# A change to a kernel

A Trainium2 kernel in raw Bass. Each change is traced through the code before it is run; then its result is given, and at the end why.

## The inputs

From the reference program:

~~~python
D_MODEL = 1024
BATCH = 1
SEQ = 1024
DEPTH = 2
CHUNK = 64
CONV_WIDTH = 512
CONV_GROUPS = 8
CONV_K = 3
RWKV_WIDTH = 512
RWKV_HEAD = 64
RWKV_HEADS = RWKV_WIDTH // RWKV_HEAD
D_DECAY_LORA = 64
D_AAA_LORA = 64
D_GATE_LORA = 128
A_COLS = 3 * CONV_WIDTH
RWKV_COLS = 3 * RWKV_WIDTH + D_DECAY_LORA + D_AAA_LORA + D_GATE_LORA
EVEN_IN_COLS = A_COLS + RWKV_COLS
EVEN_MIX_WIDTH = CONV_WIDTH + RWKV_WIDTH
N_HEADS = 16
N_KV_HEADS = 2
GROUP = N_HEADS // N_KV_HEADS
HEAD_DIM = 64
WINDOW = 128
WINDOW_CHUNKS = WINDOW // CHUNK
BAND = WINDOW_CHUNKS * CHUNK
QKV_COLS = (N_HEADS + 2 * N_KV_HEADS) * HEAD_DIM
D_FF = 4 * D_MODEL
EPS = 1e-6
LNX_EPS = 64e-5
NEG_INF = -1e30
N_EVEN = (DEPTH + 1) // 2
N_ODD = DEPTH // 2
kernel_name = "hybrid_conv_rwkv7_swa_sink_encoder"
_drawn_inputs = setup_inputs
def setup_inputs(seed: int = 0) -> dict:
    key = jax.random.key(seed)
    ks = jax.random.split(key, 32)
    nrm = lambda k, shape, scale: jax.random.normal(k, shape, jnp.float32) * scale
    d = D_MODEL
    return {
        "x": nrm(ks[0], (BATCH, SEQ, d), 1.0),
        "norm_mix": 1.0 + nrm(ks[1], (DEPTH, d), 0.02),
        "norm_mlp": 1.0 + nrm(ks[2], (DEPTH, d), 0.02),
        "mlp_up": nrm(ks[3], (DEPTH, d, D_FF), d ** -0.5),
        "mlp_down": nrm(ks[4], (DEPTH, D_FF, d), D_FF ** -0.5),
        "w_in_ab": nrm(ks[5], (N_EVEN, d, EVEN_IN_COLS), d ** -0.5),
        "conv_w": nrm(ks[6], (N_EVEN, CONV_K, CONV_WIDTH), CONV_K ** -0.5),
        "shift_mu": jax.random.uniform(ks[7], (N_EVEN, RWKV_COLS), jnp.float32),
        "w0": jax.random.uniform(ks[8], (N_EVEN, RWKV_WIDTH), jnp.float32, -3.0, 1.0),
        "w_decay2": nrm(ks[9], (N_EVEN, D_DECAY_LORA, RWKV_WIDTH), 0.5 * D_DECAY_LORA ** -0.5),
        "a0": nrm(ks[10], (N_EVEN, RWKV_WIDTH), 0.1),
        "w_aaa2": nrm(ks[11], (N_EVEN, D_AAA_LORA, RWKV_WIDTH), 0.5 * D_AAA_LORA ** -0.5),
        "w_gate2": nrm(ks[12], (N_EVEN, D_GATE_LORA, RWKV_WIDTH), D_GATE_LORA ** -0.5),
        "k_k": 0.85 + nrm(ks[13], (N_EVEN, RWKV_WIDTH), 0.05),
        "k_a": 1.0 + nrm(ks[14], (N_EVEN, RWKV_WIDTH), 0.05),
        "r_k": nrm(ks[15], (N_EVEN, RWKV_HEADS, RWKV_HEAD), 0.1),
        "lnx_w": 1.0 + nrm(ks[16], (N_EVEN, RWKV_WIDTH), 0.02),
        "lnx_b": nrm(ks[17], (N_EVEN, RWKV_WIDTH), 0.02),
        "w_out_ab": nrm(ks[18], (N_EVEN, EVEN_MIX_WIDTH, d), EVEN_MIX_WIDTH ** -0.5),
        "w_qkv": nrm(ks[19], (N_ODD, d, QKV_COLS), d ** -0.5),
        "q_gain": 1.0 + nrm(ks[20], (N_ODD, HEAD_DIM), 0.02),
        "k_gain": 1.0 + nrm(ks[21], (N_ODD, HEAD_DIM), 0.02),
        "sinks": nrm(ks[22], (N_ODD, N_HEADS), 0.5),
        "w_o": nrm(ks[23], (N_ODD, N_HEADS * HEAD_DIM, d), (N_HEADS * HEAD_DIM) ** -0.5),
    }
def setup_inputs(seed=0):
    import zlib
    import numpy as np
    out = dict(_drawn_inputs(seed))
    spreads = {}
    factors = {'w_decay2': 3.162,
     'a0': 3.376,
     'k_k': 8.0,
     'k_a': 3.184,
     'lnx_w': 8.0,
     'lnx_b': 8.0,
     'q_gain': 8.0,
     'k_gain': 8.0,
     'sinks': 4.662}
    for name, (base, spread) in spreads.items():
        noise = np.random.default_rng([zlib.crc32(name.encode()), seed]).standard_normal(out[name].shape)
        drawn = base * np.exp(spread * noise) if base else spread * noise
        out[name] = __import__('jax').numpy.asarray(drawn.astype(out[name].dtype))
    for name, factor in factors.items():
        out[name] = (out[name] * factor).astype(out[name].dtype)
    return out
~~~

## The kernel

This version passes the check below. Parts that the changes do not touch are left out, as marked.

~~~python
from contextlib import ExitStack
import numpy as np
import concourse.bass as bass
from concourse import mybir
from concourse.alu_op_type import AluOpType as ALU
ACT = mybir.ActivationFunctionType
AXX = mybir.AxisListType.X
F32 = mybir.dt.float32
F32R = mybir.dt.float32r
P = 128
D = 1024
S = 1024
KD = D // P
HALF = 512
NT = S // P
RH = 64
# ... lines 17 to 22 left out
NQ, NKV = 16, 2
WIN = 192
# ... lines 25 to 28 left out
C_END = C_DIST + 2 * WIN
# ... lines 30 to 39 left out
def shape_constants():
    c = np.zeros((P, C_END), np.float32)
    i = np.arange(P)
    row, col = i[:, None], i[None, :]
# ... lines 44 to 48 left out
    row, col = i[:, None] % 32, np.arange(32)[None, :]
# ... lines 50 to 55 left out
    row, col = i[:, None], i[None, :]
    c[:, C_RST:C_RST + 4 * P] = (np.arange(4 * P) % P != 0)[None, :]
    key = np.arange(WIN)[None, :]
    dist = np.abs(row - key + RH).astype(np.float32)
    seen = (key // RH == row // RH) | (key // RH == row // RH + 1)
    c[:, C_DIST:C_DIST + WIN] = np.where(seen, dist, np.float32(1e34))
    first = seen & (key >= RH)
    c[:, C_DIST + WIN:C_END] = np.where(first, dist, np.float32(1e34))
    return c
def hybrid_trunk(nc, x, norm_mix, norm_mlp, mlp_up, mlp_down, w_in_ab, conv_w, shift_mu, w0,
# ... lines 66 to 70 left out
    def at(name, shape, kb, dt=F32):
        return nc.alloc_sbuf_tensor_at(name, [P] + shape, dt, offset=base + int(kb * 1024))
# ... lines 73 to 90 left out
    RKV = at("rkv", [12, S], 120)
# ... lines 92 to 96 left out
    CON = at("constants", [C_END], 189)
    LOR = at("lora_w", [3, 4 * P], 197)
    VT = at("vectors", [96], 203)
    SNK = at("sink_cols", [NQ], 203.375)
    NSNK = at("minus_sinks", [NQ], 203.4375)
    GS = at("decay_ends", [2, 2, 4], 188.90625)
    GSR = at("decay_ends_raw", [2, 4], 188.96875)
    NR = at("key_norms", [2 * NP_], 188.84375)
    VR = at("group_norms", [2 * NP_], 188.875)
# ... lines 106 to 117 left out
    ARBK = at("a_r_b_k_dec", [2, 4, 4, P], 16)
# ... lines 119 to 125 left out
    SQO = at("head_squares", [4, P], 184)
    BON = at("bonus", [2, 4, P], 180)
    SP_ = at("state_in", [4, P], 186)
    GG = at("decay_to_next", [4], 188)
    Q = at("q_then_o", [KD, S], 120)
    K2 = at("k_zero_padded", [NKV, 2, S + RH], 152)
    VP = at("v_padded", [S + 2 * RH], 169.5)
    QR = at("head_roots", [2 * NT], 188.75)
# ... lines 134 to 143 stand in the diff
    with ExitStack() as ctx:
        PS = ctx.enter_context(nc.psum_tensor("ps", [P, 8, HALF], F32))
        def sem(name):
            return ctx.enter_context(nc.semaphore(name))
        w_load = [sem("w_load0"), sem("w_load1")]
        w_hi, w_lo = sem("w_hi_done"), sem("w_lo_done")
        acc_done = sem("acc_done")
        acc_free = [sem("acc_free0"), sem("acc_free1")]
        h_hi, h_lo = sem("h_hi_done"), sem("h_lo_done")
        ident_in, const_in, late_in = sem("ident_in"), sem("const_in"), sem("late_const_in")
        x_in = [sem(f"x_in{j}") for j in range(NT)]
        lora_zero, dist_in = sem("lora_pads_zero"), sem("distances_in")
        vec_t, vec_ok, eps_set = sem("vectors_transposed"), sem("vectors_ready"), sem("eps_set")
        pads_zero, conv_zero, shift_zero = sem("attn_pads_zero"), sem("conv_zero"), sem("shift_zero")
        x_tr, x_ev, x_gain = sem("x_transposed"), sem("x_evacuated"), sem("x_gained")
        block = ctx.enter_context(nc.Block())
        seq = {"act": sem("act_waited"), "pool": sem("pool_waited"), "dve": sem("dve_waited"), "pe": sem("pe_waited")}
        def waited(engine, name):
            engine.sem_inc(seq[name], 1)
        ident = CON[:, C_ID:C_ID + P]
        blk = CON[:, C_BLK:C_BLK + P]
        ones = CON[:, C_ONE:C_ONE + P]
        def vb(row, n=4, m=P):
# ... lines 167 to 169 left out
        def acc(a_slot, half=None):
            return (PS[:, 2 * a_slot:2 * a_slot + 2, :] if half is None
                    else PS[:, 2 * a_slot + half, :])
# ... lines 173 to 180 left out
        def load_unit(sp, slot, u, src, k=8):
            sp.wait_ge(w_lo, u + 1)
            sp.dma_start(WR[:, slot].rearrange("p (k n) -> p k n", k=k), src).then_inc(w_load[slot], 16)
        def split_hi(act, slot, n, need):
            act.wait_ge(w_load[slot], 16 * n + 16)
            act.wait_ge(acc_done, need)
            nc.scalar.copy(WH[:, slot], WR[:, slot]).then_inc(w_hi, 1)
# ... lines 188 to 191 left out
        def load_stage(sp, name, src, units):
            u0, _ = STAGE[name]
            with sp.Fori(0, units // 2) as i:
                for j in range(2):
                    load_unit(sp, j, u0 + 2 * i + j, src[:, :, bass.ds((2 * i + j) * P, P)])
        w_sum, s_hi, s_lo = sem("weight_sums"), sem("weight_sums_hi"), sem("weight_sums_lo")
        def sums_done(engine, group, d):
            engine.wait_ge(w_sum, 16 * group + (16 + 4 * d + 4))
        def load_mlp(sp, l):
            u0, _ = STAGE[f"mlp{l}"]
            with sp.Fori(0, NG) as g:
                for j in range(4):
                    load_unit(sp, j % 2, u0 + 8 * g + j, wup[l][:, :, bass.ds(g * 512 + j * P, P)])
                for d in range(4):
                    src = wdn[l][bass.ds(g, 1)].rearrange("a p k n -> p (a k) n")
                    load_unit(sp, d % 2, u0 + 8 * g + 4 + d, src[:, :, 256 * d:256 * d + 256], k=4)
        def product(t, slot, a_slot, a_half, u, nk, step, off, xh, xl, ready=None, new_unit=True, between=None):
# ... lines 209 to 211 left out
            for k in range(nk):
                if between and k in between:
                    between[k]()
                if ready is not None:
                    t.wait_ge(ready[0], ready[1] + k + 1)
                w_h = WH[:, slot, k * step + off:k * step + off + P]
                w_l = WL[:, slot, k * step + off:k * step + off + P]
                for ww, xx in ((w_h, xh), (w_h, xl), (w_l, xh)):
                    first, last = k == 0 and ww is w_h and xx is xh, k == nk - 1 and ww is w_l
                    for half in range(2):
                        m = nc.tensor.matmul(acc(a_slot, half), ww,
                                             xx[:, k, half * HALF:(half + 1) * HALF],
# ... lines 224 to 232 left out
        class Track:
            def __init__(self, name, steps, start=0):
                self.sem, self.steps, self.next, self.start = sem(name), steps, 0, start
            def done(self, instruction, step):
                assert self.steps[self.next] == step, (self.steps[self.next], step)
                self.next = (self.next + 1) % len(self.steps)
                instruction.then_inc(self.sem, 1)
            def wait(self, engine, chunk, step):
                engine.wait_ge(self.sem, len(self.steps) * chunk + (self.start + self.steps.index(step) + 1))
# ... lines 242 to 245 left out
        dn_pe = Track("down_products", DOWN, start=1)
        dn_dve = Track("down_added", DOWN)
        squares = Track("relu_squared", ["r0", "r1", "r2b", "r2a", "r3b", "r3a"])
        sums_dve = Track("operand_sums", ["t1_0", "t1_1", "t2_0", "t3_0", "t4_0", "t2_1", "t3_1", "t4_1"])
        OPERANDS = ["t1_0", "b11_0", "t1_1", "b11_1", "t2_0", "b22_0", "t3_0", "b21_0", "t4_0",
                    "t2_1", "b22_1", "t3_1", "b21_1", "t4_1"]
        op_hi = Track("operands_hi", OPERANDS)
        op_lo = Track("operands_lo", OPERANDS)
        half_done, half_staged = sem("last_up_half_done"), sem("last_up_half_staged")
        out_tr, out_st, out_dma = sem("out_transposed"), sem("out_staged"), [sem("out_dma0"), sem("out_dma1")]
# ... lines 256 to 287 left out
        def mlp_pe(t, l):
# ... lines 289 to 292 left out
            def up_by_halves(g, j):
# ... lines 294 to 296 left out
                for half in (1, 0):
# ... lines 298 to 303 left out
                    m.then_inc(half_done if half else acc_done, 1)
# ... lines 305 to 376 left out
        sq_pool, sq_last, ss_add = sem("squares_pool"), sem("last_square"), sem("squares_added")
        ss_tok, rms_done, rinv_done = sem("sum_squares_tokens"), sem("rms_done"), sem("rms_inverted")
        rinv_tr, ri_done = sem("rms_inverse_transposed"), sem("rms_inverse_ready")
        x_sq = sem("x_squared")
# ... lines 381 to 401 left out
        q_sq, q_add = sem("next_norm_squares"), sem("next_norm_squares_added")
# ... lines 403 to 466 left out
        def rms_spread(act, n):
            act.wait_ge(rinv_tr, n + 1)
            nc.scalar.copy(RI[:, :], PS[:, 4:6, :].rearrange("p b n -> p (b n)")).then_inc(ri_done, 1)
# ... lines 470 to 500 left out
        def bank(n):
            return PS[:, n, :].rearrange("p (a m) -> p a m", m=P)
        def scale_out(dve, dst, slot):
            nc.vector.tensor_tensor(dst, acc2(slot), RI[:, :], ALU.mult).then_inc(acc_free[slot], 1)
        def h_lo_split(dve, f, k, src, pos=None):
            pos = k if pos is None else pos
            dve.wait_ge(h_hi, 8 * f + pos + 1)
            nc.vector.tensor_tensor(Hl[:, k], src, Hh[:, k].bitcast(F32), ALU.subtract).then_inc(h_lo, 1)
        R = (ST1[:, 0:S], ST2[:, 0:S])
        T0H, T1H = slice(0, HALF), slice(HALF, S)
        def mlp_act(act, l, g, last=False, norm_next=False):
# ... lines 512 to 517 left out
            def sums_hi(d):
                sums_done(act, G, d)
                nc.scalar.copy(WSH[:, d % 2], WSR[:, d % 2]).then_inc(s_hi, 1)
            act.wait_ge(dn_pe.sem, 28 * G + 1)
# ... lines 522 to 565 left out
        def out_copy(act, k):
# ... lines 567 to 569 left out
            nc.scalar.copy(OT[:, j].rearrange("p t n -> p (t n)"), acc2(j)).then_inc(out_st, 1)
# ... lines 571 to 589 left out
        def mlp_dve(dve, l, g, last=False, norm_next=False):
# ... lines 591 to 597 left out
            def lo(dst, src, hi_, step):
                op_hi.wait(dve, G, step)
# ... lines 600 to 603 left out
            def add(step, chunk, half, bank_n, before=None):
                dn_pe.wait(dve, G, step)
# ... lines 606 to 717 left out
        conv_step, conv_done, ya_out = sem("conv_step"), sem("conv_done"), sem("ya_out")
        gl_free = sem("conv_output_left")
        shift_diff, shift_done = sem("shift_diff"), sem("shift_done")
        lora_act = sem("lora_inputs_activated")
        x_out, x_back = sem("x_spilled"), sem("x_back")
        last_half, last_steps = sem("last_in_half_done"), sem("last_in_half_steps")
# ... lines 724 to 780 left out
        def last_shift_first_half(dve):
            dst = RKV[:, 11, 0:HALF]
# ... lines 783 to 786 left out
            nc.vector.tensor_tensor(dst, ST1[:, 0:HALF], ST1[:, 1:HALF + 1], ALU.subtract).then_inc(last_steps, 1)
# ... lines 788 to 794 left out
        def last_shift_second_half(dve):
            dst = RKV[:, 11, HALF:S]
            dve.wait_ge(acc_free[1], 14)
            nc.vector.tensor_tensor(dst, ST1[:, HALF:S], ST1[:, HALF + 1:S + 1], ALU.subtract).then_inc(shift_diff, 1)
# ... lines 799 to 801 left out
        def shift(dve, n, m, slot, half, dst):
            st = (ST0, ST1)[slot]
            dve.wait_ge(acc_done, 2 * half + (slot + 3))
            dve.wait_ge(shift_done, n + 1)
            scale_out(dve, st[:, 1:S + 1], slot)
            dve.wait_ge(acc_free[slot], half + 2)
# ... lines 808 to 813 left out
        two = (0, 1)
# ... lines 815 to 836 left out
        state_zero, blocks_zero = sem("state_zero"), sem("inverse_blocks_zero")
        B_T, B_Y, B_M, B_Z, B_H, B_PREP, B_OUT = 0, 1, (2, 3), 4, 5, 6, 7
        A_, R_, B_, K_ = 0, 1, 2, 3
        TOK_SLOT = {"tok1": (0, B_M[0]), "tok2": (1, B_M[0]), "tok3": (2, B_M[1])}
        def at_start(tile, n):
            return isinstance(tile, int) and tile < n
# ... lines 843 to 846 left out
        def half_rows(i):
            return slice(RH * i, RH * i + RH)
# ... lines 849 to 858 left out
        def first_prep_pe(t):
# ... lines 860 to 885 left out
            for half in two:
# ... lines 887 to 891 left out
                m.then_inc(acc_done if half else last_half, 1)
            t.wait_ge(acc_free[0], 14)
        def first_prep_act(act):
# ... lines 895 to 904 left out
            prep_dve.wait(act, 0, "rcp")
            dst, src = by_head(T6[:, :], NR[:, :])
# ... lines 907 to 911 left out
            prep_act.wait(act, 0, "e1")
# ... lines 913 to 915 left out
        def first_prep_dve(dve, rkv_shift):
# ... lines 917 to 956 left out
            prep_act.wait(dve, 0, "e2")
# ... lines 958 to 964 left out
        def body_pe(t, n):
# ... lines 966 to 987 left out
            def row_products(q, b):
                for j in two:
                    for par in two:
                        rows = half_rows(par)
# ... lines 992 to 995 left out
            def to_tokens(name):
                for p in range(4):
                    src = {"tok1": ARBK[:, s, B_, p], "tok2": ARBK[:, s, K_, p],
# ... lines 999 to 1004 left out
            if inv:
# ... lines 1006 to 1009 left out
                for p in range(4):
                    for q in range(4):
                        for par in two:
                            rows, cols = half_rows(par), quarter(q)
# ... lines 1014 to 1034 left out
            if state:
# ... lines 1036 to 1041 left out
                for p in range(4):
                    MM(bank(B_OUT)[:, p], SP_[:, p], ARBK[:, c % 2, R_, p], start=False, stop=False,
                       skip_group_check=True)
                st_dve.wait(t, c, "u")
                if c < NT - 1:
                    for left, right in ((TOK[:, 1], TOK[:, 2]), (TOK[:, 0], UU)):
                        for h in range(8):
                            m = MM(PS[half_rows(h % 2), B_M[0], RH * (h // 2):RH * (h // 2) + RH],
                                   left[:, RH * h:RH * h + RH], right[:, RH * h:RH * h + RH],
                                   start=right is not UU and h < 2, stop=right is UU,
                                   skip_group_check=True)
# ... lines 1053 to 1153 left out
            if inv:
# ... lines 1155 to 1161 left out
                inv_act.wait(t, n, "half")
# ... lines 1163 to 1179 left out
        def body_act(act, n):
# ... lines 1181 to 1193 left out
            if state:
                st_pe.wait(act, c, "o")
                waited(act, "act")
# ... lines 1197 to 1212 left out
            if prep:
                prep_dve.wait(act, e, "rcp")
                dst, src = by_head(T6[:, :], NR[:, :])
# ... lines 1216 to 1224 left out
            if state:
                out_dve.wait(act, c, "rcp")
                dst, src = by_head(SQO[:, :], VR[:, :])
# ... lines 1228 to 1235 left out
            if prep:
# ... lines 1237 to 1239 left out
                prep_act.wait(act, e, "e1")
# ... lines 1241 to 1265 left out
        def body_dve(dve, n):
# ... lines 1267 to 1284 left out
            def state_step(op, other, waits, steps):
                for par in two:
                    waits(par)
# ... lines 1288 to 1312 left out
            if state and c < NT - 1:
                state_step(ALU.add, lambda par: PS[half_rows(par), B_M[0], 0:4 * RH].rearrange("p (a m) -> p a m", m=RH),
                           lambda par: sums_pe.wait(dve, c, "s"), "s1_")
                next_dve.wait(dve, c, "gg")
                state_step(ALU.mult, lambda par: GG[half_rows(par)].unsqueeze(2).to_broadcast([RH, 4, RH]),
                           lambda par: st_dve.wait(dve, c, f"s1_{par}"), "s2_")
# ... lines 1319 to 1383 left out
            if state:
                out_pe.wait(dve, c, "vt")
                out_dve.done(TT(part(c, 4), part(c, 4), bank(B_OUT), ALU.mult), "m1")
# ... lines 1387 to 1394 left out
            if prep:
# ... lines 1396 to 1398 left out
                prep_act.wait(dve, e, "e2")
# ... lines 1400 to 1409 left out
            if prep:
# ... lines 1411 to 1413 left out
                V.done(TT(BON[:, e % 2], bank(B_PREP), part(e, 8), ALU.mult), "bon")
# ... lines 1415 to 1422 left out
            if state:
                out_pe.wait(dve, c, "gate")
                out_dve.wait(dve, c, "m4")
                out_dve.done(TT(part(c, 0), part(c, 4), bank(B_OUT), ALU.mult), "yb")
# ... lines 1427 to 1445 left out
        ya_back, ya_last = sem("ya_back"), sem("ya_last_back")
        def mixed_source(k):
            return RKV[:, k + 8] if k < 4 else RKV[:, k - 4]
        def mixed_act(act, k):
# ... lines 1450 to 1454 left out
            nc.scalar.copy(Hh[:, k], mixed_source(k)).then_inc(h_hi, 1)
# ... lines 1456 to 1461 left out
        qk_sq, qk_ms, qk_sd, qk_rc, qk_ex, qk_tr, qk_norm = (
            sem("qk_squared"), sem("qk_mean_square"), sem("qk_root"), sem("qk_inverted"), sem("qk_expanded"),
            sem("qk_inverse_transposed"), sem("qk_normed"))
        k2_in, v_tr, v_tok = sem("k2_in"), sem("v_transposed"), sem("v_token_major")
        SQB = (SQ[:, 0:S], ST2[:, 0:S])
        STB = (ST0[:, 0:S], ST1[:, 0:S])
        def qkv_pe(t):
            u0, a0_ = STAGE["qkv"]
            def unit(j, slot, half, between, ready=None):
                product(t, slot, slot, a0_ // 2 + half, u0 + j, 8, P, 0, Hh, Hl, ready=ready, between=between)
            def mean_square(n, slot):
                t.wait_ge(qk_sq, n + 1)
                for tile in range(NT):
                    m = nc.tensor.matmul(PS[:, 4, 2 * tile:2 * tile + 2], SQB[slot][:, tile * P:tile * P + P],
                                         blk[:, 0:P:RH], start=True, stop=True)
                m.then_inc(qk_ms, 1)
            def spread(n, slot):
                t.wait_ge(qk_ex, n + 1)
                t.wait_ge(qk_norm, n + 2)
                for tile in range(NT):
                    m = nc.tensor.transpose(bank(6 + tile // 4)[:, tile % 4],
                                            SQB[slot][:, tile * P:tile * P + P], ident)
# ... lines 1484 to 1488 left out
            unit(0, 0, 0, norm_between(t, "qkv"), ready=(h_lo, 8 * H_FILL["qkv"]))
            unit(1, 1, 0, norm_steps(0, 0))
            with t.Fori(0, 3) as i:
                unit(2 * i + 2, 0, i + 1, norm_steps(2 * i + 1, 1))
                unit(2 * i + 3, 1, i + 1, norm_steps(2 * i + 2, 0))
            unit(8, 0, 4, norm_steps(7, 1))
            def spread_and_scores():
# ... lines 1496 to 1507 stand in the diff
            def inverse_root(n, slot):
                act.wait_ge(qk_norm, n + 1)
                nc.scalar.activation(SQB[slot], STB[slot], ACT.Square).then_inc(qk_sq, 1)
                act.wait_ge(qk_ms, n + 1)
                nc.scalar.activation(QR[:, :], PS[:, 4, 0:2 * NT], ACT.Sqrt, bias=VT[:, 90:91], scale=1.0 / RH)\
                    .then_inc(qk_sd, 1)
                act.wait_ge(qk_rc, n + 1)
                nc.scalar.copy(SQB[slot].rearrange("p (a m) -> p a m", m=RH), QR[:, :].unsqueeze(2).to_broadcast(
                    [P, 2 * NT, RH])).then_inc(qk_ex, 1)
            def step(j, slot, i, n):
# ... lines 1518 to 1520 left out
            step(0, 0, 0, 0)
            step(1, 1, 0, 1)
            with act.Fori(0, 3) as i:
                step(2 * i + 2, 0, i + 1, 2 * i + 2)
                step(2 * i + 3, 1, i + 1, 2 * i + 3)
            act.wait_ge(acc_free[0], a0_ // 2 + 6)
            inverse_root(8, 0)
        def qkv_dve(dve):
            u0, a0_ = STAGE["qkv"]
            def stage(j, slot, n, dst):
                dve.wait_ge(acc_done, a0_ + j + 3)
                dve.wait_ge(qk_norm, n + 1)
                scale_out(dve, dst, slot)
# ... lines 1534 to 1537 left out
            def norm(n, slot, dst):
                invert(n)
                nc.vector.scalar_tensor_tensor(dst, STB[slot], VT[:, V_QS:V_QS + 1], acc_banks67, ALU.mult,
                                               ALU.mult).then_inc(qk_norm, 1)
            def q(n):
                return Q[:, bass.ds(n, 1), :].rearrange("p a n -> p (a n)")
# ... lines 1544 to 1547 left out
            for kv in two:
                rows = slice(RH * kv, RH * kv + RH)
                m = nc.vector.scalar_tensor_tensor(K2[rows, kv, kv, RH:RH + S], STB[0][rows], VT[rows, V_KG:V_KG + 1],
                                                   acc_banks67[rows], ALU.mult, ALU.mult)
# ... lines 1552 to 1554 left out
            norm(1, 1, Q[:, 0])
# ... lines 1556 to 1563 left out
            nc.vector.tensor_scalar(NSNK[:, :], SNK[:, :], -1.0, None, ALU.mult).then_inc(nsnk_ok, 1)
            dve.wait_ge(nsnk_ok, 1)
# ... lines 1566 to 1571 left out
            nc.vector.scalar_tensor_tensor(Q[:, 7], STB[0], VT[:, V_QS:V_QS + 1], acc_banks67, ALU.mult,
                                           ALU.mult).then_inc(qk_norm, 1)
            first_scores_dve(dve, 2)
            dve.wait_ge(acc_done, a0_ + 9 + 3)
            first_scores_dve(dve, 3)
            dve.wait_ge(pads_zero, 3)
            scale_out(dve, VP[:, RH:RH + S], 1)
# ... lines 1579 to 1597 stand in the diff
                return PS[:, 4:6, 0:2 * WIN] if g == 3 else PS[:, 0:2, 0:2 * WIN]
            return PS[:, 2 * (g % 2):2 * (g % 2) + 2, 0:2 * WIN]
        def probs(tile, s, g):
            return PF[g][:, :, :] if at_start(tile, 1) and g < 3 else PP[:, s, 4 * g:4 * g + 4]
        def q_tile(pool, tile, s):
            if not at_start(tile, 2):
                sc_pe.wait(pool, tile - 2, "sc3")
                waited(pool, "pool")
            q_pool.done(nc.gpsimd.tensor_copy(QST[:, s], Q[:, :, bass.ds(tile * P, P)]), "q")
        q_first = sem("first_q_blocks")
        def first_pool(pool):
            pool.wait_ge(acc_done, STAGE["qkv"][1] + 8 + 3)
            pool.wait_ge(qk_norm, 2 + 7)
            nc.gpsimd.tensor_copy(QF[:, 0:6], Q[:, 0:6, 0:P]).then_inc(q_first, 1)
            pool.wait_ge(qk_norm, 2 + 9)
# ... lines 1613 to 1626 stand in the diff
                    t.wait_ge(k2_in, 32)
                    t.wait_ge(q_first, 1)
                    t.wait_ge(acc_free[0], STAGE["qkv"][1] // 2 + 6)
                elif g < 3:
                    sc_dve.wait(t, 0, f"b{g - 1}")
                else:
                    q_pool.wait(t, 0, "q")
                    t.wait_ge(qk_sd, 9)
                q = QF
            else:
                if g == 0:
                    q_pool.wait(t, tile, "q")
                if g >= 2:
                    sc_dve.wait(t, tile, f"b{g - 2}")
                elif at_start(tile, 2):
                    sc_dve.wait(t, 0, ("b2", "b3")[g])
                    if g:
                        t.wait_ge(acc_free[1], STAGE["qkv"][1] // 2 + 6)
                else:
                    sc_dve.wait(t, tile - 1, f"b{g + 2}")
                q = QST[:, s]
            for j in two:
# ... lines 1649 to 1683 stand in the diff
                score_products(t, 1, 1, 0)
                v_transposes(t)
                return
            for g in range(4):
                if new is not None and g < 3:
                    score_products(t, new, s, g + 1)
                if g == 3 and new is not None and not (isinstance(new, int) and new == NT - 1):
                    score_products(t, new + 1, 1 - s, 0)
                if old is not None:
                    probs_transposes(t, old, 1 - s, g)
            if old is not None:
                value_products(t, old, 1 - s)
        def scores_dve(dve, new, s, g):
            hs = slice(4 * g, 4 * g + 4)
            first = C_DIST + WIN if at_start(new, 1) else C_DIST
            sc_pe.wait(dve, new, f"sc{g}")
            if not at_start(new, 2):
                pv_pe.wait(dve, new - 2, f"tb{g}")
            p = probs(new, s, g)
            for j in range(4):
                m = nc.vector.scalar_tensor_tensor(
                    p[:, j], CON[:, first:first + WIN], -slopes[4 * g + j],
                    score_banks(new, g)[:, j // 2, WIN * (j % 2):WIN * (j % 2) + WIN], ALU.mult, ALU.add)
# ... lines 1707 to 1717 left out
        def round_dve(dve, new, old, s):
            o = 1 - s
            if at_start(new, 1):
                return
            for g in range(4):
                hs = slice(4 * g, 4 * g + 4)
                if new is not None:
                    scores_dve(dve, new, s, g)
                if old is not None:
                    if g == 0:
                        if at_start(old, 1):
                            v_tokens_dve(dve)
                        sc_act.wait(dve, old, "sink")
                        pv_dve.done(nc.vector.tensor_tensor(STA[:, o, 4], STA[:, o, 4], STA[:, o, 5], ALU.add), "den")
# ... lines 1732 to 1739 stand in the diff
                            pr, pr, STA[:, o, 4, hs].unsqueeze(2).to_broadcast([P, 4, WIN]),
                            ALU.mult), f"p{g}")
                        if new is None:
                            split_lo(dve, 0, STAGE["wo"][0])
# ... lines 1744 to 1759 stand in the diff
                    for h in range(4 * g, 4 * g + 4):
                        p = probs(new, s, g)[:, h % 4]
                        m = nc.scalar.activation(p, p, ACT.Exp, bias=STA[:, s, 2, h:h + 1],
                                                 accum_out=STA[:, s, 4, h:h + 1])
                    sc_act.done(m, f"e{g}")
                    if g == 3:
                        sc_dve.wait(act, new, "sink")
# ... lines 1767 to 1778 stand in the diff
                return
            if new is not None and not (isinstance(new, int) and new == NT - 1):
                q_tile(pool, new + 1, o)
            if old is not None:
                pv_dve.wait(pool, old, "rcp")
                for g in (1, 2, 3):
                    hs = slice(4 * g, 4 * g + 4)
                    pr = probs(old, o, g)
                    p_pool.done(nc.gpsimd.tensor_tensor(
# ... lines 1788 to 1796 stand in the diff
            one_round(engine, 0, None, 0)
            one_round(engine, 1, 0, 1)
            with engine.Fori(0, (NT - 4) // 2) as i:
                for j in two:
                    one_round(engine, 2 * i + (2 + j), 2 * i + (1 + j), j)
            one_round(engine, NT - 2, NT - 3, 0)
            one_round(engine, NT - 1, NT - 2, 1)
            one_round(engine, None, NT - 1, 0)
        def attn_split(eng, act):
            for k in range(KD):
                if act:
                    if k == 0:
                        pv_act.wait(eng, NT - 1, "o1")
                    nc.scalar.copy(Hh[:, k], Q[:, k]).then_inc(h_hi, 1)
                else:
                    h_lo_split(eng, 4, k, Q[:, k])
        OT = at("out_chunk", [2, NT, P], 32)
        GX = [b[:, 0:S].rearrange("p (k n) -> p k n", k=KD) for b in (ST1, ST2)]
        def x_banks(tile):
            return PS[:, 4 + 2 * (tile % 2):6 + 2 * (tile % 2), :].rearrange("p b (k n) -> p (b k) n", n=P)
# ... lines 1817 to 1828 left out
        def _(sp):
            sp.dma_start(CON[:, 0:C_MU], consts[:, 0:C_MU]).then_inc(ident_in, 16)
            for row, src in PARAMETER_ROWS[0:7]:
                sp.dma_start(VROW[row:row + src.shape[0], :], src).then_inc(const_in, 16)
            with sp.Fori(0, 2) as i:
                for q in range(2):
                    for r in range(3):
                        load_unit(sp, (3 * q + r) % 2, 6 * i + 3 * q + r,
                                  win[:, :, bass.ds(i * 256 + (512 * r + P * q), P)])
# ... lines 1838 to 1842 left out
            sp.dma_start(SNK[:, :], sinks.to_broadcast([P, NQ])).then_inc(late_in, 16)
            for j in two:
                load_unit(sp, j, 12 + j, win[:, :, 3072 + P * j:3072 + P * j + P])
            with sp.Fori(0, 6) as i:
                for j in two:
                    load_unit(sp, j, 14 + 2 * i + j, win[:, :, bass.ds(i * 256 + (1536 + P * j), P)])
            u0 = STAGE["out"][0]
            for j in two:
# ... lines 1851 to 1853 left out
            with sp.Fori(1, 4) as i:
                for j in two:
                    load_unit(sp, j, u0 + 2 * i + j, wout[:, :, bass.ds((2 * i + j) * P, P)])
            load_mlp(sp, 0)
            u0 = STAGE["qkv"][0]
            for j in two:
# ... lines 1860 to 1862 left out
            with sp.Fori(0, 3) as i:
                for j in two:
                    load_unit(sp, j, u0 + 2 + 2 * i + j, wqkv[:, :, bass.ds((2 * i + (1 + j)) * P, P)])
# ... lines 1866 to 1870 left out
            for j in two:
                sp.sem_inc(out_dma[j], 16)
            with sp.Fori(0, KD // 2) as i:
                for j in two:
                    sp.wait_ge(out_st, 2 * i + (j + 3))
                    sp.dma_start(oo[bass.ds(2 * i + j, 1)].rearrange("a p t n -> p (a t) n"), OT[:, j])\
                        .then_inc(out_dma[j], 16)
            for j in two:
                sp.wait_ge(out_dma[j], 16 * (KD // 2 + 1))
        @block.gpsimd
        def _(pool):
# ... lines 1882 to 1925 left out
            nc.gpsimd.memset(VP[:, 0:RH], 0.0).then_inc(pads_zero, 1)
            nc.gpsimd.memset(VP[:, RH + S:], 0.0).then_inc(pads_zero, 1)
            pool.wait_ge(qk_norm, 3)
            for kv in two:
                here, there = slice(RH * kv, RH * kv + RH), slice(RH * (1 - kv), RH * (1 - kv) + RH)
                pool.dma_start(K2[there, kv, 1 - kv, RH:RH + S], K2[here, kv, kv, RH:RH + S]).then_inc(k2_in, 16)
# ... lines 1932 to 1936 left out
        def x_high(act, tile):
            act.wait_ge(x_gain, tile + 1)
            nc.scalar.copy(Hh[:, :, tile * P:tile * P + P], GX[tile % 2]).then_inc(h_hi, 1)
        @block.scalar
        def _(act):
            for row, src in PARAMETER_ROWS[7:]:
                act.dma_start(VROW[row:row + src.shape[0], :], src).then_inc(const_in, 16)
            for half in two:
                act.dma_start(VROW[V_QG:V_QG + 1, RH * half:RH * half + RH], q_gain).then_inc(const_in, 16)
                act.dma_start(VROW[V_KG:V_KG + 1, RH * half:RH * half + RH], k_gain).then_inc(const_in, 16)
            for tile in range(NT):
                cols = slice(tile * P, tile * P + P)
                act.wait_ge(x_tr, tile + 3)
                nc.scalar.copy(X[:, :, cols], x_banks(tile)).then_inc(x_ev, 1)
# ... lines 1951 to 1985 left out
        def _(t):
            t.sem_inc(acc_done, 2)
            t.sem_inc(dn_pe.sem, 1)
# ... lines 1989 to 2009 left out
            nc.tensor.transpose(PS[:, 3, 0:V_ROWS], VROW[0:V_ROWS, :], ident[0:V_ROWS, 0:V_ROWS]).then_inc(vec_t, 1)
# ... lines 2011 to 2035 left out
        def _(dve):
# ... lines 2037 to 2045 left out
            nc.vector.tensor_copy(VT[:, 0:V_ROWS], PS[:, 3, 0:V_ROWS]).then_inc(vec_ok, 1)
# ... lines 2047 to 2102 left out
~~~

## The check

Each version is built for the chip and then run in the instruction-level simulator with its race detector on. The run must end, and the outputs must be finite and agree with the reference within bounds. A version can fail by a data race, a semaphore race, a deadlock, NaN or inf, wrong values, a read of memory that it has not written, or a refusal by the build. The simulator fills memory that was never written with NaN and refuses most reads of bytes that still belong to an earlier tile. The race detector takes semaphore waits and drains, with what follows from them, as order. Queue order serves between TensorE's matmuls and transposes, except in the row-tile case below; on another engine it does not order a compute instruction's write after an earlier compute instruction's read, whatever the distance. It also counts as data races, when nothing orders them, two engines on one PSUM bank and 32-partition quadrant, reads included; two matmuls from different row tiles of one tiling mode into one bank and quadrant; and two Pool instructions in which different Q7 cores both read or both write the same 16 partitions, the cores being counted from each operand's start partition. A wait on an engine's compute instruction covers its earlier compute instructions. Most reads of SBUF or PSUM bytes last written under another tensor's name are refused, padding included.

## Change 1, to the kernel above

~~~diff
--- before.py
+++ after.py
@@ -134,10 +134,11 @@
     SQ = at("squares", [S], 198.5)
     QST = at("q_tile", [2, KD, P], 32)
     VST = at("v_window", [2, 2, P], 43)
-    VTOK = at("v_token_major", [9, P], 190.5)
+    VTOK = at("v_token_major", [NT, P], 190.5)
+    VREST = at("v_rest_twice", [NT, P], 198.5)
     PP = at("probs", [2, NQ, WIN], 50)
     PTA = at("probs_t_a", [NQ, P], 74)
-    PTB = at("probs_t_b", [NQ, P], 82)
+    PTB = at("probs_t_b", [NKV, 4, P], 82)
     STA = at("softmax_stats", [2, 6, NQ], 195.25)
     QF = at("first_q_tile", [KD, P], 112)
     PF = (at("first_probs0", [4, WIN], 180.5), at("first_probs1", [4, WIN], 183.5), at("first_probs2", [4, WIN], 104))
@@ -1496,12 +1497,20 @@
                 spread(8, 0)
                 score_products(t, 0, 0, 2)
             unit(9, 1, 4, {2: scores(0), 3: lambda: mean_square(8, 0), 4: scores(1), 6: spread_and_scores})
+        def turned(dst, src, half):
+            if half:
+                return nc.tensor.matmul(dst, src, ident, start=True, stop=True)
+            return nc.tensor.transpose(dst, src, ident)
         def v_transposes(t):
             t.wait_ge(acc_free[1], STAGE["qkv"][1] // 2 + 6)
             t.wait_ge(qk_norm, 2 + 9)
             sc_dve.wait(t, 0, "b3")
-            for n in range(9):
-                m = nc.tensor.transpose(bank((6, 7, 5)[n // 4])[:, n % 4], VP[:, P * n:P * n + P], ident)
+            for n in range(NT):
+                m = nc.tensor.transpose(bank(6 + n // 4)[:, n % 4], VP[:, P * n:P * n + P], ident)
+            m.then_inc(v_tr, 1)
+            for n in range(NT):
+                for half in two:
+                    m = turned(bank(4 + n // 4)[half_rows(half), n % 4], VP[:, P * n + P:P * n + P + RH], half)
             m.then_inc(v_tr, 1)
         def qkv_act(act):
             u0, a0_ = STAGE["qkv"]
@@ -1579,19 +1588,23 @@
             first_sink_dve(dve)
         def v_tokens_dve(dve):
             dve.wait_ge(v_tr, 1)
-            for n in (0, 1, 2):
-                rows = 4 if n < 2 else 1
-                nc.vector.tensor_copy(VTOK[:, 4 * n:4 * n + rows], bank((6, 7, 5)[n])[:, 0:rows]).then_inc(v_tok, 1)
+            for n in two:
+                nc.vector.tensor_copy(VTOK[:, 4 * n:4 * n + 4], bank(6 + n)).then_inc(v_tok, 1)
+        v_rest = sem("v_rest_token_major")
+        def v_rest_act(act):
+            act.wait_ge(v_tr, 2)
+            for n in two:
+                nc.scalar.copy(VREST[:, 4 * n:4 * n + 4], bank(4 + n)).then_inc(v_rest, 1)
         q_pool = Track("q_tile_copied", ["q"])
-        v_pool = Track("v_tile_copied", ["v"])
+        v_pool = Track("v_tile_copied", ["own", "rest"])
         p_pool = Track("probs_pool", ["p1", "p2", "p3"])
         sc_pe = Track("score_pe", [f"sc{g}" for g in range(4)])
-        pv_pe = Track("value_pe", [f"t{w}{g}" for g in range(4) for w in "ab"] + ["pv"])
+        pv_pe = Track("value_pe", [f"t{w}{g}" for g in range(4) for w in "ab"] + ["pv0", "pv1"])
         sc_dve = Track("score_dve", [f"{w}{g}" for g in range(4) for w in ("b", "max", "neg")] + ["sink"])
-        pv_dve = Track("value_dve", ["den", "rcp", "p0", "e0", "e1", "e2", "e3"])
+        pv_dve = Track("value_dve", ["den", "rcp", "p0"])
         sc_act = Track("score_act", [f"e{g}" for g in range(4)] + ["sink"])
-        pv_act = Track("value_act", [f"e{g}" for g in range(4)] + ["o0", "o1"])
-        ptb_zero, nsnk_ok = sem("probs_rest_zero"), sem("minus_sinks_ready")
+        pv_act = Track("value_act", ["e0", "e1", "r0", "e2", "e3", "r1", "o0", "o1"])
+        nsnk_ok = sem("minus_sinks_ready")
         slopes = [2.0 ** (-8.0 * (h + 1) / NQ) for h in range(NQ)]
         def score_banks(tile, g):
             if at_start(tile, 1):
@@ -1613,14 +1626,13 @@
             q_pool.done(nc.gpsimd.tensor_copy(QF[:, 6:8], Q[:, 6:8, 0:P]), "q")
             pool.wait_ge(acc_done, STAGE["qkv"][1] + 9 + 3)
             q_tile(pool, 1, 1)
-            q_pool.wait(pool, 1, "q")
-            nc.gpsimd.memset(PTB[RH:P], 0.0).then_inc(ptb_zero, 1)
-            pool.wait_ge(ptb_zero, 1)
         def v_tile(pool, tile, s):
             if not at_start(tile, 2):
-                pv_pe.wait(pool, tile - 2, "pv")
+                pv_pe.wait(pool, tile - 2, "pv1")
                 waited(pool, "pool")
-            v_pool.done(nc.gpsimd.tensor_copy(VST[:, s], VTOK[:, bass.ds(tile, 2), :]), "v")
+            for n, (v, step) in enumerate(((VTOK, "own"), (VREST, "rest"))):
+                v_pool.done(nc.gpsimd.tensor_copy(VST[:, s, n], v[:, bass.ds(tile, 1), :].rearrange("p a n -> p (a n)")),
+                            step)
         def score_products(t, tile, s, g):
             if at_start(tile, 1):
                 if g == 0:
@@ -1649,35 +1661,41 @@
                 m = nc.tensor.matmul(score_banks(tile, g)[:, j].rearrange("p (a m) -> p a m", a=2), q[:, 2 * g + j],
                                      K2[:, g // 2, :, bass.ds(tile * P, WIN)], start=True, stop=True)
             sc_pe.done(m, f"sc{g}")
+        TA_BANK = (4, 6, 7, 4)
         def probs_transposes(t, tile, s, g):
             if g:
                 p_pool.wait(t, tile, f"p{g}")
             else:
-                pv_dve.wait(t, tile, f"p{g}")
-            if g > 0:
-                pv_act.wait(t, tile, f"e{g - 1}")
-                pv_dve.wait(t, tile, f"e{g - 1}")
+                pv_dve.wait(t, tile, "p0")
+            if g == 3:
+                pv_act.wait(t, tile, "e0")
+            elif at_start(tile, 1):
+                t.wait_ge(v_rest, 2)
+            else:
+                pv_act.wait(t, tile - 1, ("r1", "o0", "o1")[g])
+            if g == 2:
+                pv_act.wait(t, tile, "r0")
             for j in range(4):
-                m = nc.tensor.transpose(bank(4)[:, j], probs(tile, s, g)[:, j, 0:P], ident)
+                m = nc.tensor.transpose(bank(TA_BANK[g])[:, j], probs(tile, s, g)[:, j, 0:P], ident)
             pv_pe.done(m, f"ta{g}")
             for j in range(4):
-                m = nc.tensor.transpose(bank(5)[0:RH, j], probs(tile, s, g)[:, j, P:WIN], ident)
+                m = turned(bank(5)[half_rows(g % 2), j], probs(tile, s, g)[:, j, P:WIN], g % 2)
             pv_pe.done(m, f"tb{g}")
         def value_products(t, tile, s):
-            pv_act.wait(t, tile, "e3")
-            pv_dve.wait(t, tile, "e3")
-            v_pool.wait(t, tile, "v")
-            if at_start(tile, 1):
-                t.wait_ge(ptb_zero, 1)
-            else:
-                pv_act.wait(t, tile - 1, "o1")
-            for kv in range(NKV):
-                for n, pt in enumerate((PTA, PTB)):
-                    for par in two:
-                        o = PS[RH * par:RH * par + RH, 6 + kv].rearrange("p (a m) -> p a m", m=P)
-                        m = nc.tensor.matmul(o, VST[:, s, n, RH * kv:RH * kv + RH], pt[:, 8 * kv + par:8 * kv + 8:2],
-                                             start=n == 0, stop=n == 1)
-            pv_pe.done(m, "pv")
+            v_pool.wait(t, tile, "rest")
+            for g in range(4):
+                kv, half = g // 2, g % 2
+                if g < 3:
+                    pv_act.wait(t, tile, ("r0", "e2", "r1")[g])
+                for par in two:
+                    o = PS[half_rows(par), 6 + half].rearrange("p (k a m) -> p k a m", k=NKV, m=P)[:, kv]
+                    nc.tensor.matmul(o, VST[:, s, 0, RH * kv:RH * kv + RH], PTA[:, 4 * g + par:4 * g + 4:2],
+                                     start=True, stop=False, skip_group_check=True)
+                    m = nc.tensor.matmul(o, VST[half_rows(half), s, 1, RH * kv:RH * kv + RH],
+                                         PTB[half_rows(half), kv, par:4:2],
+                                         start=False, stop=True, skip_group_check=True)
+                if g > 1:
+                    pv_pe.done(m, f"pv{half}")
         def round_pe(t, new, old, s):
             if at_start(new, 1):
                 score_products(t, 0, 0, 3)
@@ -1732,8 +1750,6 @@
                         pv_dve.wait(dve, old, "den")
                         pv_dve.done(nc.vector.reciprocal(STA[:, o, 4], STA[:, o, 4]), "rcp")
                         pv_dve.wait(dve, old, "rcp")
-                    else:
-                        rest_copy(dve, old, g - 1)
                     if g == 0:
                         pr = probs(old, o, 0)
                         pv_dve.done(nc.vector.tensor_tensor(
@@ -1744,16 +1760,11 @@
             if new is not None:
                 sc_dve.wait(dve, new, "neg3")
                 sc_dve.done(nc.vector.tensor_tensor(STA[:, s, 3], SNK[:, :], STA[:, s, 2], ALU.add), "sink")
-            if old is not None:
-                rest_copy(dve, old, 3)
-        def rest_copy(dve, tile, g):
-            pv_pe.wait(dve, tile, f"tb{g}")
-            if g == 0 and not at_start(tile, 1):
-                pv_pe.wait(dve, tile - 1, "pv")
-            pv_dve.done(nc.vector.tensor_copy(PTB[0:RH, 4 * g:4 * g + 4], bank(5)[0:RH]), f"e{g}")
         def round_act(act, new, old, s):
             if new is None:
                 split_hi(act, 0, STAGE["wo"][0] // 2, STAGE["wo"][1] + 1)
+            if at_start(old, 1):
+                v_rest_act(act)
             for g in range(4):
                 if new is not None:
                     sc_dve.wait(act, new, f"neg{g}")
@@ -1767,12 +1778,17 @@
                         sc_act.done(nc.scalar.activation(STA[:, s, 5], STA[:, s, 3], ACT.Exp), "sink")
                 if old is not None:
                     pv_pe.wait(act, old, f"ta{g}")
-                    pv_act.done(nc.scalar.copy(PTA[:, 4 * g:4 * g + 4], bank(4)), f"e{g}")
+                    pv_act.done(nc.scalar.copy(PTA[:, 4 * g:4 * g + 4], bank(TA_BANK[g])), f"e{g}")
+                    if g % 2:
+                        pv_pe.wait(act, old, f"tb{g}")
+                        pv_act.done(nc.scalar.copy(PTB[:, g // 2], bank(5)), f"r{g // 2}")
             if old is not None:
-                pv_pe.wait(act, old, "pv")
-                waited(act, "act")
-                for kv in range(NKV):
-                    pv_act.done(nc.scalar.copy(Q[:, 4 * kv:4 * kv + 4, bass.ds(old * P, P)], bank(6 + kv)), f"o{kv}")
+                for half in two:
+                    pv_pe.wait(act, old, f"pv{half}")
+                    waited(act, "act")
+                    pv_act.done(nc.scalar.copy(
+                        Q[:, :, bass.ds(old * P, P)].rearrange("p (k h a) m -> p h k a m", k=NKV, h=2)[:, half],
+                        bank(6 + half).rearrange("p (k a) m -> p k a m", k=NKV)), f"o{half}")
         def round_pool(pool, new, old, s):
             o = 1 - s
             if at_start(new, 1):
@@ -1788,9 +1804,9 @@
                         pr, pr, STA[:, o, 4, hs].unsqueeze(2).to_broadcast([P, 4, WIN]),
                         ALU.mult), f"p{g}")
             if at_start(old, 1):
-                pool.wait_ge(v_tok, 3)
+                pool.wait_ge(v_tok, 2)
+                pool.wait_ge(v_rest, 2)
                 v_tile(pool, 0, 0)
-                v_pool.wait(pool, 0, "v")
             if new is not None:
                 v_tile(pool, new, s)
         def attention(engine, one_round):
~~~

### Trace

1. The hunks, in order.
- Allocation: `VTOK` shrinks to `[NT, P]`; new `VREST` `[NT, P]` at 198.5 KiB; `PTB` becomes `[NKV, 4, P]`.
- `turned` and `v_transposes`: 8 transposes into banks 6, 7, then 16 half writes into banks 4, 5; `v_tr` counts to 2.
- `v_tokens_dve` copies banks 6, 7; new `v_rest_act` copies banks 4, 5 to `VREST`, semaphore `v_rest`; the Tracks get new steps; `ptb_zero` goes.
- `first_pool` loses the `PTB` memset and its waits; `v_tile` makes two copies.
- `probs_transposes` uses `TA_BANK = (4, 6, 7, 4)` and both halves of bank 5; `value_products` has 64-row matmuls into banks 6, 7.
- `round_dve` loses `rest_copy`; `round_act` copies `PTA`, `PTB`, `Q`; `round_pool` waits on `v_tok` 2 and `v_rest` 2.

2. `VREST` space. It takes 8·128·4 = 4096 bytes, 198.5 to 202.5 KiB, the same bytes as `SQ` and below `VT` at 203. `VTOK` ends at 194.5. Does the write race earlier `SQ` users? `SQB[0]` is last read by TensorE in `spread(8, 0)`; `v_rest_act` waits `v_tr` 2, a later TensorE instruction, which covers it. ScalarE's own broadcast copy into `SQB[0]` precedes `spread` through `qk_ex`. Later uses of these bytes lie in left-out lines.

3. `v_transposes`. The source `VP[:, P*n+P : P*n+P+RH]` ends at column 1088 for n = 7, inside 1152, and `VP[:, RH+S:]` starts at 1088. The output is 64 partitions by 128 columns; half 1 computes `src.T @ ident` onto partitions 64 to 127. Both have 128 contraction rows. Are banks 4 and 5 free? `score_banks` for tile 0, g = 3 is `PS[:, 4:6]`, and `sc_dve.wait(t, 0, "b3")` covers its reader. `t.wait_ge(qk_sd, 9)` covers ScalarE's read of bank 4. VectorE reads banks 6, 7 after `v_tr` 1 while TensorE writes 4, 5: different banks.

4. First trip, old = 0. Bank 4 (`ta0`) waits `v_rest` 2, after ScalarE's reads of banks 4 and 5. Is bank 6 (`ta1`) written while `v_tokens_dve` still reads it? `probs_transposes` g = 0 waits `pv_dve` "p0", issued on VectorE after both `v_tokens_dve` copies, and a wait covers earlier instructions. Closed by `pv_dve.wait(t, tile, "p0")`.

5. Middle trip, transposes. `pv_act` has 8 steps per tile: e0, e1, r0, e2, e3, r1, o0, o1, the order `round_act` issues them. For tile 3:
- `ta0` into bank 4 and `tb0` into bank 5 wait tile 2 "r1", value 16+6 = 22, covering e3 and the bank 5 read.
- `ta1` into bank 6 waits "o0", 23; `ta2` into bank 7 waits "o1", 24.
- `tb2` waits own "r0", 27; `ta3` waits own "e0", 25.
ScalarE reads bank 5 only after tb1 and tb3, when both halves are written. During e0 TensorE writes banks 5 and 6; during r0 it is held before `ta2`.

6. SBUF overwrites of `PTA` and `PTB`. `rest_copy` carried a wait on the previous "pv". ScalarE waits `pv0` and `pv1` of tile 2 before its `o` copies, and a wait holds the instructions issued after it, so e0 and r0 of tile 3 follow those reads. All 128 partitions of `PTB[:, kv]` are now written, so the memset is not needed.

7. Pool. The removed `q_pool.wait(pool, 1, "q")` and `v_pool.wait(pool, 0, "v")` separated Pool instructions. All remaining copies start at partition 0 on 128 partitions, so each core keeps its own 16 partitions. `VST[:, s]` is rewritten after `pv1` of tile−2. `value_products` waits "rest", 2·tile+2, which covers "own".

8. Cycles. Round (new = 1, old = 0): ScalarE waits `v_tr` 2, which TensorE gives in round 0 after "b3". TensorE's `ta2` needs r0, which needs tb1, which needs Pool "p1", which needs VectorE "rcp"; none of these waits on `ta2`. `value_products(old)` needs `v_tile(old)`, issued a round earlier, or for tile 0 after `v_tok` and `v_rest`. No cycle forms.

9. Values. g covers heads 4g to 4g+3, kv = g//2, half = g%2. The rest probabilities of g sit on partitions `half_rows(g % 2)` of `PTB[:, kv]`, and `VREST` holds the same 64 keys on both halves. The output for par, a is head 4g+2a+par; the `Q` chunk is 4kv+2h+a, that is 2g+a with rows par: consistent. Written-bits: g = 2 reopens bank 6 with `start=True` after the g = 0 group has closed; the Trainium skill's page "PSUM — Partial Sum Buffer" says this clears bits only, so columns 0 to 255 keep their data. par 0 and par 1 use different quadrants.

10. Banks 6, 7 against ScalarE in `value_products`. g = 0 writes bank 6 after "r0", covering e1. g = 1 writes bank 7 after "e2". g = 2 waits "r1", covering e3 for g = 3. o0 reads bank 6 after `pv0` while g = 3 writes bank 7. These close.

11. Row tiles in `value_products`. The rest matmuls contract over 64 rows and write 64 partitions: row tile 0 for half 0, row tile 64 for half 1. Do two different row tiles of one mode meet in one bank and quadrant? Half 0 always writes bank 6 and half 1 always bank 7 (`PS[half_rows(par), 6 + half]`), so each bank sees a single 64-row tile. The `start=True` matmul before each uses all 128 rows, another tiling mode. The skill's PSUM page describes the collision for different row tiles of one tiling mode, and the check is worded alike. The remaining question is queue order between the 128-row matmul and the following 64-row matmul at row 64 on the same bytes. The skill's page "TensorE: Matmul & The Clock Gate" states that matmuls start and end in program order. Other crossings: the row-64 matmul of g = 3 reads `PTB`, `VST` and writes bank 7; the next TensorE write to bank 7, `ta2`, waits "o1". Across tiles the same bank keeps the same row tile.

12. Operand legality. `VST[half_rows(half)]` and `PTB[half_rows(half)]` start on the same partition, 0 or 64; the output starts at 0 or 64, 256 columns inside one bank. The moving pattern `par:4:2` gives [64, 2, 128]. `turned` with half 1 is an fp32 matmul with a 64-column stationary operand and fp32 PSUM output. The `Q` view rearranges a dynamic slice to [128, 2, 2, 128], three free dimensions, matching the source view. How the builder treats this rearrangement is not printed.

13. Weighing. No certain fault was found. The riskiest new access is the row-64 matmul accumulating into bank 7 directly behind a 128-row matmul, which is another tiling mode, with `6 + half` giving each 64-row tile its own bank. Next come the `VREST` bytes shared with `SQ`, closed by `act.wait_ge(v_tr, 2)`, and the four-dimensional dynamic `Q` write. The forecast is a pass, with a data race as the likeliest alternative.

Verdict before the run: it passes the check (chance of passing: 66 in 100).

### Result

The version passed the check. It also gave the right result on a Trainium2 chip.

## Why change 1 passed

A near version failed with a data race:

~~~text
PsumBankConflict: PSUM bank conflict (core 0): PE WRITE(ps) and the earlier PE WRITE(ps) both use PSUM bank 6, partitions 0-31, and nothing orders them: the earlier instruction is PE instruction #8989 and engine PE is only synchronized with PE instructions through #8967. PSUM collision: two Tensor Engine matmuls from different row tiles (stationary operands at SBUF partitions 0 and 64, tiling mode 64x64) write the same PSUM bank quadrant (partitions 0-63 and 0-63) without ordering. The PE array runs different row tiles of one tiling mode concurrently; on trn2 this is NRT error 1004 (PSUM_COLLISION) at 4 or more fp32 columns per matmul and silently wrong sums at 1-2 columns.
[cut]
~~~

From that version to this one:

~~~diff
--- before.py
+++ after.py
@@ -1684,16 +1684,17 @@
         def value_products(t, tile, s):
             v_pool.wait(t, tile, "rest")
-            for kv in range(NKV):
-                pv_act.wait(t, tile, f"r{kv}")
+            for g in range(4):
+                kv, half = g // 2, g % 2
+                if g < 3:
+                    pv_act.wait(t, tile, ("r0", "e2", "r1")[g])
                 for par in two:
-                    o = PS[half_rows(par), 6 + kv].rearrange("p (a m) -> p a m", m=P)
-                    nc.tensor.matmul(o, VST[:, s, 0, RH * kv:RH * kv + RH], PTA[:, 8 * kv + par:8 * kv + 8:2],
+                    o = PS[half_rows(par), 6 + half].rearrange("p (k a m) -> p k a m", k=NKV, m=P)[:, kv]
+                    nc.tensor.matmul(o, VST[:, s, 0, RH * kv:RH * kv + RH], PTA[:, 4 * g + par:4 * g + 4:2],
                                      start=True, stop=False, skip_group_check=True)
-                    for half in two:
-                        m = nc.tensor.matmul(o[:, 2 * half:2 * half + 2],
-                                             VST[half_rows(half), s, 1, RH * kv:RH * kv + RH],
-                                             PTB[half_rows(half), kv, par:4:2],
-                                             start=False, stop=True, skip_group_check=True)
-                pv_pe.done(m, f"pv{kv}")
+                    m = nc.tensor.matmul(o, VST[half_rows(half), s, 1, RH * kv:RH * kv + RH],
+                                         PTB[half_rows(half), kv, par:4:2],
+                                         start=False, stop=True, skip_group_check=True)
+                if g > 1:
+                    pv_pe.done(m, f"pv{half}")
         def round_pe(t, new, old, s):
             if at_start(new, 1):
@@ -1783,8 +1784,10 @@
                         pv_act.done(nc.scalar.copy(PTB[:, g // 2], bank(5)), f"r{g // 2}")
             if old is not None:
-                for kv in range(NKV):
-                    pv_pe.wait(act, old, f"pv{kv}")
+                for half in two:
+                    pv_pe.wait(act, old, f"pv{half}")
                     waited(act, "act")
-                    pv_act.done(nc.scalar.copy(Q[:, 4 * kv:4 * kv + 4, bass.ds(old * P, P)], bank(6 + kv)), f"o{kv}")
+                    pv_act.done(nc.scalar.copy(
+                        Q[:, :, bass.ds(old * P, P)].rearrange("p (k h a) m -> p h k a m", k=NKV, h=2)[:, half],
+                        bank(6 + half).rearrange("p (k a) m -> p k a m", k=NKV)), f"o{half}")
         def round_pool(pool, new, old, s):
             o = 1 - s
~~~

The change puts the rest probabilities of even and odd `g` on the two partition halves of `PTB` and holds the same 64 rest keys on both halves of `VREST`, so the rest matmuls in `value_products` contract over 64 rows and run as two row tiles, with stationary operands `VST[half_rows(half), s, 1, ...]` starting at partition 0 or 64. The deciding rule is stated by the check and by the near version's message, and the Trainium skill's page "PSUM — Partial Sum Buffer" agrees: two matmuls from different row tiles of one tiling mode may not write one bank and quadrant unordered, and queue order does not serve between them.

The near version chose the bank by `6 + kv` and looped `for half in two:` inside it. Both row tiles then wrote `o[:, 2 * half:2 * half + 2]` back to back: disjoint columns, same bank, same partitions. The message fits kv = 0, par = 0: bank 6, stationary operands at partitions 0 and 64, mode 64x64, output partitions 0-63. The message gives no source line, but among the lines that differ only those two matmuls have these operands and this output.

This version uses `PS[half_rows(par), 6 + half]`, so bank 6 receives only row tile 0 of that mode and bank 7 only row tile 64. The `start=True` matmul on the same bytes contracts over 128 rows, another mode. The `Q` copy reads `bank(6 + half)` to match.

The trace in hindsight. Step 11 decided it: it asked whether two row tiles of one mode share a bank and closed the question with `6 + half`, the line that separates this version from the failing one. The result settles three doubts: the row-64 matmul accumulating directly behind a 128-row matmul raised no conflict and gave right values on a chip; the builder accepted the rearranged dynamic `Q` view, which step 12 left open; and `VREST` sharing bytes with `SQ` raised no race or refused read. Step 2 rested on left-out lines for later uses of the bytes of `SQ`, and step 12 on unprinted builder behaviour.

To carry over. When a change cuts a matmul's contraction to 64 rows and takes operands from both partition halves, list for each PSUM bank and quadrant which row tiles of that tiling mode write it; disjoint columns and TensorE queue order do not separate them. Check that the bank or the quadrant follows the row tile, or that a wait that covers the earlier matmul, or an explicit drain, stands between the two matmuls.
